# A change to a kernel

A Trainium2 kernel in Tile. Each change is traced through the code before it is run; then its result is given, and at the end why.

## The inputs

From the reference program:

~~~python
D_MODEL = 1024
BATCH = 1
SEQ = 256
DEPTH = 2
GRID_W = 64
CTX_LEN = 256
EPS = 1e-6
F32 = jnp.float32
D_MIX = D_MODEL
N_MIXERS = 4
D_GROUP = D_MIX // N_MIXERS
HY_ORDER = 2
HY_HEADS = 4
HY_SHORT = 3
HY_EMB = 33
HY_BANDS = (HY_EMB - 1) // 2
HY_FFN = 64
HY_TARGET = 1e-2
HY_FAST_PCT = 0.3
HY_SLOW_PCT = 1.5
GM_CHUNK = 128
GM_HEADS = 4
CV_WIDTH = 31
CV_GROUPS = 4
MLA_HEADS = 4
MLA_NOPE = 64
MLA_ROPE = 32
MLA_V = 64
MLA_Q_RANK = 192
MLA_KV_RANK = 128
ROPE_BASE = 10000.0
ATTN_BLOCK = 128
N_EXPERTS = 16
N_EXPERT_GROUPS = 4
EXPERTS_PER_GROUP = N_EXPERTS // N_EXPERT_GROUPS
TOP_K = 2
GROUP_SCORE_TOPK = 2
D_EXPERT = 512
HY_COLS = (HY_ORDER + 1) * D_GROUP
GM_COLS = 2 * D_GROUP
CV_COLS = 2 * D_GROUP
MQ_COLS = MLA_Q_RANK
MKV_COLS = MLA_KV_RANK + MLA_ROPE
HY_OFF = 0
GM_OFF = HY_OFF + HY_COLS
CV_OFF = GM_OFF + GM_COLS
MQ_OFF = CV_OFF + CV_COLS
MKV_OFF = MQ_OFF + MQ_COLS
IN_COLS = MKV_OFF + MKV_COLS
kernel_name = "hybrid_hymba_flow_block"
~~~

The reference program's inputs, by name, type and shape:

~~~text
x: float32 [1, 256, 1024]
c: float32 [1, 1024]
ctx: float32 [1, 256, 1024]
c_ctx: float32 [1024]
ada_w: float32 [2, 1024, 6144]
ada_b: float32 [2, 6144]
norm1_g: float32 [2, 1024]
norm2_g: float32 [2, 1024]
w_in: float32 [2, 1024, 2144]
hy_short_w: float32 [2, 3, 768]
hy_short_b: float32 [2, 768]
hy_f_w1: float32 [2, 33, 64]
hy_f_b1: float32 [2, 64]
hy_f_freq: float32 [2, 64]
hy_f_w2: float32 [2, 64, 64]
hy_f_b2: float32 [2, 64]
hy_f_w3: float32 [2, 64, 1024]
hy_bias: float32 [2, 2, 256]
gm_ln_g: float32 [2, 256]
gm_ln_b: float32 [2, 256]
gm_ws: float32 [2, 4, 128, 128]
gm_bs: float32 [2, 4, 128]
cv_dw_w: float32 [2, 31, 256]
cv_dw_b: float32 [2, 256]
cv_ln_g: float32 [2, 256]
cv_ln_b: float32 [2, 256]
mla_qa_norm: float32 [2, 192]
w_uq: float32 [2, 192, 384]
mla_kva_norm: float32 [2, 128]
w_ukv: float32 [2, 128, 512]
mix_norm_g: float32 [2, 1024]
w_out: float32 [2, 1024, 1024]
w_router: float32 [1024, 16]
router_bias: float32 [16]
exp_w_gate: float32 [2, 16, 1024, 512]
exp_w_up: float32 [2, 16, 1024, 512]
exp_w_down: float32 [2, 16, 512, 1024]
final_norm_g: float32 [1024]
~~~

## The kernel

This version passes the check below. Parts that the changes do not touch are left out, as marked.

~~~python
import math
from contextlib import ExitStack
import numpy as np
import concourse.bass as bass
import concourse.tile as tile
from concourse import mybir
from concourse._compat import with_exitstack
F32 = mybir.dt.float32
F32R = mybir.dt.float32r
I32 = mybir.dt.int32
AF = mybir.ActivationFunctionType
OP = mybir.AluOpType
AX = mybir.AxisListType
ET = mybir.EngineType
PSUM = bass.MemoryType.PSUM
DRAM = bass.MemoryType.DRAM
D = 1024
L = 256
NE = 16
EPS = 1e-6
CH = 2048
RING = 2
ARING = 3
WIDE, MOST = (3, 5), (1, 99)
BANKS = {"tp": 1, "md": 1, "pj": 2, "sc": 2, "ob": 2}
ORDER = (0, 1, 6, 7, 4, 5, 2, 3)
MANUAL = {ET.PE}
SLOTS = (24, 24)
# ... lines 29 to 35 stand in the diff
MAGIC = 12582912.0
PI_IN = 3.1415925
T_CONST, T_CONST2 = 9.0, 17.0
T_X = (14.3, 15.8, 22.0, 23.5)
T_ADA = (7.5, 13.0, 20.5, 26.0, 29.0, 32.0, 38.0, 41.0)
def _offsets(parts):
    at, out = 0, {}
    for name, n in parts:
        out[name] = (at, n)
        at += n
    return out, at
CONST, NCONST = _offsets([
    ("ident", 128), ("ones", 128), ("sel", 2), ("df", 1024),
    ("di", 1024), ("cosq", 256), ("sinq", 256), ("ktab", 512), ("upper", 128), ("gblk", 128), ("rep", 128),
    ("iota", 128), ("iota2", 256), ("slot", 3), ("spare", 1), ("tid", 4), ("stk", 16), ("wg", 4), ("low", 16), ("gsel", 2),
])
NFIRST, NLATE = CONST["df"][0], CONST["di"][0]
FCONST, NFCONST = _offsets([("kx0", 256), ("ki0", 256), ("dec", 512)])
PAR, NPAR = _offsets([
    ("hsw", 18), ("hsb", 6), ("hyb", 4), ("cvw", 62), ("cvb", 2), ("cvg", 2), ("cvl", 2),
# ... lines 56 to 63 left out
TURNS = [4 * (p % 4) + 3 - p // 4 for p in range(NE)]
class Loom:
    def __init__(self):
        self.t, self.tasks, self.events, self.spent = 0.0, [], {}, 0.0
    def add(self, gen, rank):
        self.tasks.append([rank, len(self.tasks), gen, self.t, None])
    def fire(self, name, delay=0.0):
        self.events[name] = self.t + self.spent + delay
    def run(self, until=None):
        while self.tasks and until not in self.events:
            best, soonest = None, None
            for task in self.tasks:
                at = task[3]
                if task[4] is not None:
# ... lines 78 to 80 left out
                if soonest is None or at < soonest:
                    soonest = at
                if at <= self.t + 1e-9 and (best is None or task[:2] < best[:2]):
                    best = task
            if best is None:
                assert soonest is not None, [(x[0], x[4]) for x in self.tasks]
# ... lines 87 to 100 left out
def hybrid_block_kernel(ctx: ExitStack, tc: tile.TileContext, xin, const, fconst, par, fpar, misc, fng,
                        ada, win, wout, exps, out, dump=None, upto=99):
    nc = tc.nc
    P = 128
    kc = ctx.enter_context(tc.tile_pool(name="kc", bufs=1))
    ring = ctx.enter_context(tc.tile_pool(name="ring", bufs=1))
    psp = ctx.enter_context(tc.tile_pool(name="psp", bufs=1, space=PSUM))
    drp = ctx.enter_context(tc.tile_pool(name="drp", bufs=1, space=DRAM))
    def right(name, bufs=1):
        return tc.tile_pool(name=name, bufs=bufs, side="right")
    def bank(tag="tp"):
        return psp.tile([P, 512], F32, name="b_" + tag, tag=tag, bufs=BANKS[tag])
    class Ring:
        def __init__(self, pool, size, tag=None):
            self.pool, self.size, self.tag, self.users, self.tiles = pool, size, tag, [], []
        def next(self, n, again):
            self.users.append(n)
            i = (len(self.users) - 1) % self.size
            if self.tag is None:
                return self.pool[i]
            if again and len(self.tiles) >= self.size:
                self.tiles.append(self.tiles[-self.size])
            else:
                self.tiles.append(self.pool.tile([P, CH], F32, name="w", tag=self.tag, bufs=self.size))
            return self.tiles[-1]
    class Stream:
# ... lines 127 to 132 left out
        def pump(self, most=1 << 30):
            while self.emitted < len(self.plan) and most:
# ... lines 135 to 137 left out
                for n, r in enumerate(self.rings if kind == "exp" else self.rings[:1]):
                    old = r.users[-r.size] if len(r.users) >= r.size else -1
                    turn = TURNS.index(a // 6) if kind == "exp" and not l else 0
                    if old in self.released and not (n == 0 and turn == NE - 1):
                        free.append((-1 if n == 0 else old, n))
# ... lines 143 to 146 left out
                self.loads.append((w[:, :ap.shape[1]], ap))
# ... lines 148 to 150 left out
        def take(self, *spec):
            assert self.plan[self.taken] == spec, (self.plan[self.taken], spec)
            self.taken += 1
            return self.held.pop(self.taken - 1)
# ... lines 155 to 175 left out
    for l in range(2):
        main.plan += [("win", l, q) for q in range(9)] + [("wout", l, q) for q in range(4)]
        main.plan += [("exp", l, 6 * e + q) for e in TURNS for q in range(6)]
    loom = Loom()
    def mm(out_, lhsT, rhs, **kw):
# ... lines 181 to 184 left out
        tiles = (4 if cols <= 32 else 2 if cols <= 64 else 1) if "tile_position" in kw else 1
# ... lines 186 to 190 left out
    def transpose(out_, in_, idn):
        loom.spent += 0.215
        nc.tensor.transpose(out_, in_, idn)
    def open_wide(l, size):
        pool = ctx_wide.enter_context(tc.tile_pool(name=f"wide{l}", bufs=size))
        main.rings.append(Ring(pool, size, "w"))
        if l:
            main.rings.append(Ring(ring, ARING, "m"))
# ... lines 199 to 207 left out
    def C(name, a=0, b=None):
        at, n = CONST[name]
        return cst[:, at + a:at + (n if b is None else b)]
    def MS(name, a=0, b=None):
        at, n = MISC[name]
        return msc[:, at + a:at + (n if b is None else b)]
    ident = C("ident")
    ones = C("ones")
# ... lines 216 to 219 left out
    def inv_sqrt(pool, src, n, tag):
        r = tag if pool is None else pool.tile([P] + list(src.shape[1:]), F32, name=tag)
# ... lines 222 to 226 left out
    def copy(dst, src):
        rr["n"] += 1
        if rr["n"] % 2:
            nc.scalar.activation(dst, src, AF.Copy)
        else:
            nc.vector.tensor_copy(dst, src)
    rowp = ctx.enter_context(tc.tile_pool(name="rowp", bufs=2))
    rp = ctx.enter_context(tc.tile_pool(name="rp", bufs=1))
    def mod_cols(l, a, tag="md"):
# ... lines 236 to 238 left out
        for k in range(8):
            g = k % 4
            mm(b[32 * g:32 * g + 32, :L], lhsT=sT[:, k, :], rhs=w[:, k * L:(k + 1) * L],
               start=(k < 4), stop=(k >= 4), tile_position=(0, 32 * g))
# ... lines 243 to 246 left out
        else:
            nc.scalar.activation(r, b[:, :L], AF.Copy)
        yield 1.2
        b = bank(tag)
        for q in range(2):
            mm(b[:, 2 * q:2 * q + 2], lhsT=r[:, q * P:(q + 1) * P], rhs=C("sel"), start=True, stop=True)
# ... lines 253 to 266 left out
    def bcast(v, h, c):
        b = bank("ob")
        for q in range(4):
            nc.tensor.matmul(b[:, q * P:(q + 1) * P], lhsT=v[:, 4 * h + q, c:c + 1].to_broadcast([P, P]), rhs=ident,
                             start=True, stop=True)
        return b
    hbuf = drp.tile([512, D], F32, name="hbuf")
    kbuf = drp.tile([P, 5, 512], F32, name="kbuf")
    sums = drp.tile([1280, 512], F32, name="sums")
    xres, norms = {}, []
    fcs = {}
    def spectra(l, slot, KS):
# ... lines 279 to 300 left out
        ks = [slot("ks").rearrange("p (o c) -> p o c", o=2) for _ in range(2)]
        kd = [slot("kd").rearrange("p (o c) -> p o c", o=2) for _ in range(2)]
        ka = []
        for o in range(2):
            for tt in range(2):
                b = bank("sc")
# ... lines 307 to 315 left out
                ka.append(a)
                nc.vector.tensor_tensor(ks[tt][:, o], k[:, 0], k[:, 1], op=OP.add)
                nc.gpsimd.tensor_tensor(kd[tt][:, o], k[:, 0], k[:, 1], op=OP.subtract)
# ... lines 319 to 322 left out
        nb = bank("sc")
# ... lines 324 to 330 left out
        b = bank("sc")
        for j in range(4):
            mm(b[:, j * P:(j + 1) * P], lhsT=rn4[:, j:j + 1].to_broadcast([P, P]), rhs=ident, start=True, stop=True)
        rn = slot("rn")
        nc.scalar.activation(rn, b, AF.Copy)
        yield 0.8
        def spectrum(i, mat, src):
            b = bank("sc")
# ... lines 339 to 343 left out
        for m in range(2):
            spectrum(m, lambda tt: C("df", tt * 512 + m * P, tt * 512 + (m + 1) * P), ks)
# ... lines 346 to 355 left out
    def mix(l):
        T = 4 if l == 0 else 2
        N = T * P
        S = N // L
        hp = late_ctx.enter_context(right(f"hp{l}"))
        wp = late_ctx.enter_context(right(f"wp{l}", 2))
        with ExitStack() as vctx:
# ... lines 363 to 376 left out
            if l == 0:
                for t in range(4):
                    xres[t] = xp.tile([P, D], F32, name=f"x{t}")
# ... lines 380 to 427 left out
            def norm():
# ... lines 429 to 451 left out
                for i in range(4):
                    if l == 0:
                        yield f"mod{4 + i}"
                    bs_ = []
# ... lines 456 to 493 left out
            def mm3(dst, lhs, rhs, first, last, shared=False):
                for i, (a, b_) in enumerate(((0, 0), (1, 0), (0, 1))):
                    mm(dst, lhsT=lhs[a], rhs=rhs[b_], start=first and i == 0, stop=last and i == 2,
                       skip_group_check=shared)
# ... lines 498 to 532 left out
            def short(i):
                def f(b):
# ... lines 535 to 537 left out
                    nc.scalar.activation(z, p, AF.Identity, bias=R("hsb", i, i + 1),
                                         scale=R("hsw", i * 3 + 1, i * 3 + 2))
# ... lines 540 to 630 left out
            def attention():
# ... lines 632 to 674 left out
                for m in range(2):
                    q = slot("qn")
                    copy(q[:, :N], qproj(m, N)[:, :N])
                    qn.append(q)
                    yield 0.3
                b = qproj(2, N)
                nc.vector.tensor_mul(qr[:, :L], b[:, :L], C("cosq"))
                if l == 0:
                    nc.scalar.activation(qr[:, L:], b[:, L:N], AF.Copy)
# ... lines 684 to 686 left out
                nc.vector.tensor_mul(t1[:, :L], b2[:, :L], C("sinq"))
                nc.vector.tensor_add(qr[:, :L], qr[:, :L], t1[:, :L])
                yield 1.5
                ob = [bank("ob") for _ in range(2)]
                def unit(s, h, qt):
# ... lines 692 to 694 left out
                    b = bank("sc")
# ... lines 696 to 698 left out
                    mm(b[:, :nk], lhsT=qr[32 * h:32 * h + 32, q0:q0 + P], rhs=krp[32 * h:32 * h + 32, k0:],
                       start=False, stop=True, tile_position=(32 * h, 0))
                    mx = sm.tile([P, 3], F32, name="mx", bufs=6)
# ... lines 702 to 704 left out
                    nc.scalar.activation(p[:, :nk], b[:, :nk], AF.Exp, bias=mx[:, 0:1], scale=QSCALE,
# ... lines 706 to 710 left out
                    for k in range(nk // P):
                        transpose(b[:, k * P:(k + 1) * P], p[:, k * P:(k + 1) * P], ident)
                    pT = slot("pT")
                    copy(pT[:, :nk], b[:, :nk])
                    yield 1.5
                    for k in range(nk // P):
                        kk = k0 // P + k
                        mm(ob[h // 2][64 * (h % 2):64 * (h % 2) + 64, q0:q0 + P],
                           lhsT=va[kk // 2][:, (kk % 2) * L + h * 64:(kk % 2) * L + (h + 1) * 64],
                           rhs=pT[:, k * P:(k + 1) * P], start=(k == 0), stop=(k == nk // P - 1),
                           tile_position=(0, 64 * (h % 2)))
                jobs = [(s, h, qt) for s in range(S) for h in range(4) for qt in range(2)]
                live = []
                while jobs or live:
                    if jobs and len(live) < 2:
                        live.append([unit(*jobs.pop(0)), loom.t])
# ... lines 727 to 738 left out
                for i in range(2):
                    y = slot("ya")
                    copy(y[:, :N], ob[i][:, :N])
                    ya.append(y)
# ... lines 743 to 745 left out
            def hyena():
# ... lines 747 to 749 left out
                for o in range(2):
                    u = []
                    for tt in range(2):
                        b = bank()
                        for s in range(S):
                            for i in range(2):
                                transpose(b[:, s * L + i * P:s * L + (i + 1) * P],
                                          cur[i][:, s * L + tt * P:s * L + (tt + 1) * P], ident)
                        t_ = slot("u")
                        copy(t_[:, :N], b[:, :N])
                        u.append(t_)
                    yield 1.2
                    Y = {}
                    def KB(i):
                        return KS[i][:, o * L:(o + 1) * L][:, None, :].to_broadcast([P, S, L])
                    for m in range(2):
                        U = []
                        for f in (m, 2 + m):
                            b = bank("sc")
                            for tt in range(2):
                                mm(b[:, :N], lhsT=C("df", tt * 512 + f * P, tt * 512 + (f + 1) * P),
                                   rhs=u[tt][:, :N], start=(tt == 0), stop=(tt == 1))
                            U.append(b)
                        kr, ki, kx = KB(m), KB(2 + m), KB(m if m else 4)
                        for dst, ka, kb, sign in ((m, kr, ki, OP.subtract), (2 + m, ki, kx, OP.add)):
# ... lines 775 to 786 left out
                    for i in range(2):
                        b = bank("sc")
                        for s in range(S):
                            for j, m in enumerate((0, 2, 1, 3)):
                                mm(b[:, s * L:(s + 1) * L], lhsT=Y[m][:, s * L + i * P:s * L + (i + 1) * P],
                                   rhs=C("di", m * L, (m + 1) * L), start=(j == 0), stop=(j == 3))
# ... lines 793 to 799 left out
            def conv_out(i):
# ... lines 801 to 803 left out
                mm(b[:, :N], lhsT=C("gblk"), rhs=a, start=True, stop=True)
# ... lines 805 to 809 left out
                for t in range(T):
                    mm(b[:, 2 * t:2 * t + 2], lhsT=sq[:, t * P:(t + 1) * P], rhs=C("gsel"), start=True, stop=True)
# ... lines 812 to 817 left out
                for t in range(T):
                    mm(b[:, t * P:(t + 1) * P], lhsT=rx[:, t].rearrange("p g c -> p (g c)"), rhs=ident,
                       start=True, stop=True)
                nc.vector.tensor_mul(a, a, b[:, :N])
                nc.scalar.activation(a, a, AF.Silu, bias=R("cvl", i, i + 1), scale=R("cvg", i, i + 1))
# ... lines 823 to 828 left out
            def spatial():
                yield "gv1"
                vn = []
                for m in range(T // 2):
                    v2 = slot("vn")
                    nc.scalar.activation(v2, vb[m], AF.Gelu_apprx_tanh)
                    for t in range(2):
# ... lines 836 to 841 left out
                        nc.vector.tensor_scalar(v, v, mv[:, 0:1], r, op0=OP.subtract, op1=OP.mult)
                        nc.vector.tensor_tensor(v, v, R("glg"), op=OP.mult)
                        nc.vector.tensor_tensor(v, v, R("glb"), op=OP.add)
                    vn.append(v2)
# ... lines 846 to 848 left out
                gs = [bank("pj") for _ in range(2)]
                for t in range(T):
                    for h in range(4):
                        mm(gs[h // 2][64 * (h % 2):64 * (h % 2) + 64, t * P:(t + 1) * P],
                           lhsT=vn[t // 2][:, (t % 2) * L + h * 64:(t % 2) * L + (h + 1) * 64],
                           rhs=R("ws", h * P, (h + 1) * P), start=True, stop=True, tile_position=(0, 64 * (h % 2)))
# ... lines 855 to 862 left out
            def group(g, ys):
                r = yield from tok_inv([[(y, P, N) for y in ys]], L, "ry")
                b = tok_bcast(r, 0, N)
                for i in range(2):
                    if dump is not None:
                        dump(f"raw{l}_{g}_{i}", ys[i][:, :N])
# ... lines 869 to 886 left out
            with tc.manual_schedule(engines=MANUAL):
                loom.run("h")
            with tc.manual_schedule(engines={ET.PE}):
# ... lines 890 to 899 left out
            for k in ORDER:
                y = ys32[k]
                nc.scalar.activation(yh[:, k, :N], y[:, :N], AF.Copy)
                nc.vector.tensor_tensor(yl[:, k, :N], y[:, :N], yh[:, k, :N].bitcast(F32), op=OP.subtract)
            vctx.close()
            hx = hf = None
            if l:
                hp2 = ctx_wide.enter_context(tc.tile_pool(name="hx", bufs=1))
                hx = [hp2.tile([P, T, D], F32R, name=n) for n in ("hxh", "hxl")]
                hx.append(hp2.tile([P, T, 4, BLK], F32R, name="ohf"))
                hf2 = hp.tile([P, 2, CH], F32, name="hf2", tag="hl")
                hf = hf2[:, 0].rearrange("p (t d) -> p t d", t=T)
            def spare():
                main.rings.append(Ring(wp, 2, "ws"))
                for tag in ("hh", "hl")[:2 - l]:
                    w2 = hp.tile([P, 2, CH], F32, name="w2", tag=tag)
                    main.rings.append(Ring([w2[:, 0], w2[:, 1]], 2))
                main.pump(MOST[l])
            if l:
                at = CONST["df"][0]
                main.rings.append(Ring([hf2[:, 1], cst[:, at:at + CH]], 2))
            wide = open_wide(l, WIDE[l])
            if l == 0:
                hx = wide.tile([P, 2, CH], F32, name="hold", bufs=1)
            with tc.manual_schedule(engines={ET.PE, ET.Pool}):
                return project(l, T, S, yh, yl, split, mm3, hx, hf, hp, spare)
    def four_onehots(dst, pd, g):
        for t in range(dst.shape[1]):
            nc.vector.tensor_tensor(dst[:, t], C("iota")[:, None, :BLK].to_broadcast([P, 4, BLK]),
                                    pd[:, t].rearrange("p (i r) -> p i r", r=4)[:, :, 3 - g:4 - g].to_broadcast([P, 4, BLK]),
                                    op=OP.is_equal)
    def four_fetch(dst, hx, oh, parts):
        T = oh.shape[1]
        for q in parts:
            b = bank("ob")
            for k in range(2):
                at = (2 * q + k) * P
                for i in range(2 * T):
                    nc.tensor.matmul(b[:, k * 256:(k + 1) * 256], lhsT=hx[i % 2][:, i // 2, at:at + P],
                                     rhs=oh[:, i // 2].rearrange("p i s -> p (i s)"), start=(i == 0), stop=(i == 2 * T - 1))
            copy(dst[q // 2][:, q % 2 * 2:q % 2 * 2 + 2].rearrange("p k i s -> p (k i s)"), b)
    def project(l, T, S, yh, yl, split, mm3, hx, hf, hp, spare):
        N = T * P
        V = nc.vector
        with ExitStack() as pctx:
            sb = pctx.enter_context(right(f"sb{l}"))
            ar = sb.tile([P, 8, 2], F32, name="ar")
# ... lines 947 to 950 left out
            wra = sb.tile([P, S, 8, 32], F32, name="wra")
            sw = sb.tile([P, S, 16], F32, name="sw")
            b = bank()
            for c in range(S):
                V.tensor_tensor(wra[:, c], wr, ar[:, :, c:c + 1].to_broadcast([P, 8, 32]), op=OP.mult)
                for k in range(8):
                    nc.tensor.matmul(b[:, c * 16:(c + 1) * 16], lhsT=mT[l][:, 3, k, c:c + 1].to_broadcast([P, P]),
                                     rhs=wr[:, k, :16], start=(k == 0), stop=(k == 7))
            V.tensor_copy(sw.rearrange("p c e -> p (c e)"), b[:, :16 * S])
            a2, s2 = [[hx[:, i, c * D:(c + 1) * D] if l == 0 else xres[2 + i] for c in range(S)] for i in range(2)]
            ssq = sb.tile([P, T, 4], F32, name="ssq")
            lg = bank("md")
            if hf is None:
                hf = sb.tile([P, T, D], F32, name="hf")
            def remaining():
                for a in (ada_first + ada_rest)[24 - KEEP:]:
                    yield from mod_cols(1, a, "pj")
                    yield
                main.rings.append(Ring(ring, ARING, "m"))
                main.pump()
            late_mods = remaining() if l == 0 else iter(())
# ... lines 972 to 978 stand in the diff
                    V.tensor_mul(o, bs_[t // 2][:, (t % 2) * L:(t % 2 + 1) * L], g1[:, t // 2])
                    (nc.gpsimd if t % 2 and q < 3 else V).tensor_tensor(xres[t][:, qs], xres[t][:, qs], o, op=OP.add)
                    nc.scalar.activation(sb.tile([P, L], F32, name="junk"), xres[t][:, qs], AF.Square,
# ... lines 982 to 1005 stand in the diff
                for c in range(S):
                    for j in range(2):
                        at = c * L + j * P
                        nc.tensor.matmul(b[:, at:at + P], lhsT=mT[l][:, 2, 2 * q + j, c:c + 1].to_broadcast([P, P]),
                                         rhs=ident, start=True, stop=True)
# ... lines 1011 to 1016 stand in the diff
                        ts_ = slice(t * P, (t + 1) * P)
# ... lines 1018 to 1048 stand in the diff
                                 start=True, stop=True)
            for t in range(T):
# ... lines 1051 to 1069 stand in the diff
            above, tied = rt("above", 64), rt("tied", 64)
            for dst, op in ((above, OP.is_gt), (tied, OP.is_equal)):
                V.tensor_tensor(dst.rearrange("p t (g i j) -> p (t g) i j", i=4, j=4),
                                q4[:, :, None, :].to_broadcast([P, 4 * T, 4, 4]),
                                q4[:, :, :, None].to_broadcast([P, 4 * T, 4, 4]), op=op)
            V.tensor_tensor(tied.rearrange("p t (g m) -> p (t g) m", m=16), tied.rearrange("p t (g m) -> p (t g) m", m=16),
                            C("low")[:, None, :].to_broadcast([P, 4 * T, 16]), op=OP.mult)
            V.tensor_tensor(above, above, tied, op=OP.add)
            rank, top, gs = rt("rank", 16), rt("top", 16), rt("gs", 4)
            V.tensor_reduce(rank.rearrange("p t e -> p (t e)"), above.rearrange("p t (m j) -> p (t m) j", j=4),
                            axis=AX.X, op=OP.add)
            V.scalar_tensor_tensor(top, rank, 2.0, sel, op0=OP.is_lt, op1=OP.mult)
            V.tensor_reduce(gs.rearrange("p t g -> p (t g)"), top.rearrange("p t (g e) -> p (t g) e", e=4),
                            axis=AX.X, op=OP.add)
            red, mg = rt("red", 1), rt("mg", 4)
            V.tensor_reduce(red, gs, axis=AX.X, op=OP.max)
            V.tensor_tensor(mg, gs, red.to_broadcast([P, T, 4]), op=OP.is_equal)
            V.tensor_tensor(mg, mg, C("wg")[:, None, :].to_broadcast([P, T, 4]), op=OP.mult)
            V.tensor_reduce(red, mg, axis=AX.X, op=OP.max)
            V.tensor_tensor(mg, mg, red.to_broadcast([P, T, 4]), op=OP.is_equal)
            oh = [rt("oh1", 16), rt("oh2", 16)]
            M = rt("M", 16)
            for dst, at, op in ((M, 2.0, OP.is_lt), (oh[0], 0.0, OP.is_equal), (oh[1], 1.0, OP.is_equal)):
                V.scalar_tensor_tensor(dst.rearrange("p t (g e) -> p (t g) e", e=4),
                                       rank.rearrange("p t (g e) -> p (t g) e", e=4), at,
                                       mg.rearrange("p t g -> p (t g)")[:, :, None].to_broadcast([P, 4 * T, 4]),
                                       op0=op, op1=OP.mult)
            b = bank()
            Mf = M.rearrange("p t e -> p (t e)")
            nc.tensor.matmul(b[:, :T * 16], lhsT=C("upper"), rhs=Mf, start=True, stop=False)
# ... lines 1100 to 1106 stand in the diff
                V.tensor_reduce(gw[:, :, k:k + 1], tmp, axis=AX.X, op=OP.add)
            V.tensor_tensor(red, gw[:, :, 0:1], gw[:, :, 1:2], op=OP.add)
            V.reciprocal(red, red)
            V.tensor_tensor(gw, gw, red.to_broadcast([P, T, 2]), op=OP.mult)
            rk = []
            tid = C("tid")[:, :T]
            for k in range(2):
                r = rt(f"rk{k}", 2 - l, 16, pool=rp)
                V.tensor_tensor(r[:, :, 0], oh[k], gw[:, :, k:k + 1].to_broadcast([P, T, 16]), op=OP.mult)
# ... lines 1116 to 1144 stand in the diff
                    q = sb.tile([P, P], F32, name="q1h", tag="q1h", bufs=4)
                    V.tensor_scalar(q, C("iota"), pk[:, t, k:k + 1], None, op0=OP.is_equal)
                    nc.tensor.matmul(b[:, :16 * (2 - l)], lhsT=q, rhs=rk[k][:, t].rearrange("p a e -> p (a e)"),
                                     start=(t == 0 and k == 0), stop=(t == T - 1 and k == 1))
            idx = rp.tile([P, 17], I32, name="idx", tag="idx")
            if l == 0:
                to_index(idx[:, :16], b[:, 16:32], P, 16, sb)
                V.tensor_copy(idx[:BLK, 16:17], idx[BLK:, TURNS[0]:TURNS[0] + 1])
            gc = rp.tile([P, 2, 16], F32, name="gc", tag="gc")
            V.tensor_copy(gc[BLK:, 0], b[:BLK, :16])
            V.tensor_copy(gc[BLK:, 1], b[BLK:, :16])
            h0 = None
            if l == 0:
                h0 = rp.tile([P, 8, BLK], F32, name="h0", tag="h0")
                for j in range(2):
                    b = bank("ob")
                    r = slice(64 * j, 64 * j + 64)
                    for k in range(4):
                        nc.tensor.transpose(b[:, k * BLK:(k + 1) * BLK], g[r, k * P:(k + 1) * P], ident[r, r])
                    copy(h0[:, 4 * j:4 * j + 4].rearrange("p k s -> p (k s)"), b[:, :4 * BLK])
            b2 = bank()
            for t in range(T):
                nc.tensor.matmul(b2[:, :16], lhsT=ones, rhs=M[:, t], start=(t == 0), stop=(t == T - 1))
            cnt = rp.tile([P, 16], I32, name="cnt", tag="cnt")
            V.tensor_copy(cnt, b2[:, :16])
            if dump is not None:
                dump(f"sc{l}", sc.rearrange("p t e -> p (t e)"))
                dump(f"gw{l}", gw.rearrange("p t e -> p (t e)"))
                dump(f"M{l}", Mf)
        return dict(cnt=cnt, idx=idx, gc=gc, pd=pd, pk=pk, rk=rk, hx=hx, h0=h0, hp=hp)
    def to_index(dst, src, n, w, pool):
        e = pool.tile([P, w], F32, name="ixe")
        nc.vector.tensor_scalar(e[:n], src, 0.0, 1e6, op0=OP.is_equal, op1=OP.mult)
        nc.vector.scalar_tensor_tensor(dst, src, -1.0, e[:n], op0=OP.add, op1=OP.add)
    sT = kc.tile([P, 8, 32], F32, name="sT")
    xp = ctx.enter_context(tc.tile_pool(name="xp", bufs=1))
    def moe(l, cnt, idx, gc, pd, pk, rk, hx, h0, hp):
        T = 4 if l == 0 else 2
        N = T * P
        S = N // L
        V = nc.vector
        with ExitStack() as mctx:
            ep = mctx.enter_context(right(f"ep{l}"))
            ew = mctx.enter_context(right(f"ew{l}", 2))
# ... lines 1189 to 1198 left out
            AT = [rowp.tile([P, 4, 64], F32, name="rows") for _ in range(2)]
            OT = [ew.tile([P, N], F32R, name=f"ohT{i}", bufs=1) for i in range(2 + l)]
            ST = [[ew.tile([P, 512], F32R, name=f"st{i}{h}", bufs=1) for h in range(2)] for i in range(2 * l)]
            if l == 0:
# ... lines 1203 to 1207 left out
                for o in OT:
                    nc.scalar.activation(o.rearrange("p (a b) -> p a b", b=P), C("iota")[:, None, :].to_broadcast([P, 4, P]),
                                         AF.Copy, scale=0.0)
            pdT = ew.tile([16, N], F32R, name="pdT", bufs=1)
            pick = ew.tile([16, 16], F32R, name="pick", bufs=1)
            nc.scalar.activation(pick, ident[:16, :16], AF.Copy)
            b = bank()
            for t in range(T):
                nc.tensor.transpose(b[:16, t * P:(t + 1) * P], pd[:, t], ident)
            nc.scalar.activation(pdT, b[:16, :N], AF.Copy)
            def half_rows(ix, n, w, name):
                f = ew.tile([P, w], F32, name="rwf", tag="rwf" + name)
                V.tensor_scalar(f[:n], ix, C("spare")[:n], 2.0, op0=OP.min, op1=OP.mult)
                rows = []
                for i in range(n // BLK):
# ... lines 1223 to 1225 left out
                    rows.append(r)
# ... lines 1227 to 1233 left out
            def fill(g, ix):
                nc.gpsimd.indirect_dma_start(out=g, out_offset=None, in_=hbuf[:, :],
                                             in_offset=bass.IndirectOffsetOnAxis(ap=ix, axis=0),
                                             bounds_check=N - 1, oob_is_err=False)
            def count(e):
                return nc.values_load(cnt[0:1, e:e + 1], engines=[ET.Pool], min_val=0, max_val=N)
            def gather(p):
                e = TURNS[p]
                with tc.If(count(e) > BLK) as branch:
                    fill(G[p % 2], idx[:, e:e + 1])
                with branch.Else():
                    fill(G[p % 2][:BLK], idx[:BLK, e:e + 1])
            if l == 0:
                rows = half_rows(idx[:, :16], P, 16, "s")
                fill(G[1], idx[:, TURNS[1]:TURNS[1] + 1])
                with tc.If(count(TURNS[0]) > BLK):
                    fill(X[BLK:], idx[:BLK, 16:17])
                gather(2)
                main.rings.append(Ring([hx[:, 0], hx[:, 1]], 2))
# ... lines 1253 to 1256 left out
            def gates():
                b = bank("ob")
                for h in range(2):
                    for q in range(4):
                        nc.tensor.matmul(b[64 * h:64 * h + 64, q * P:(q + 1) * P],
                                         lhsT=mT[l][:, 5, 4 * h + q, 0:1].to_broadcast([P, 64]), rhs=ident,
                                         start=True, stop=True, tile_position=(0, 64 * h))
                V.tensor_copy(g2f, b)
            def onehot(e, cols, off=None, name=None, into=None):
                qs = []
                for t in range(T):
                    q = into[t] if into else ew.tile([P, cols.shape[1]], F32R, name=f"{name}{t}", bufs=1)
                    if off is None:
                        V.tensor_scalar(q, cols, pd[:, t, e:e + 1], None, op0=OP.is_equal)
                    else:
                        V.tensor_scalar(q, cols, off, pd[:, t, e:e + 1], op0=OP.add, op1=OP.is_equal)
                    qs.append(q)
                return qs
            def to_slots(h, b):
                copy(h.rearrange("p k s -> p (k s)"), b)
            def fetch(oh):
                h = rp.tile([P, 8, BLK], F32, name="hO", tag="h0")
                for j in range(4):
                    b = bank("ob")
                    for k in range(2):
                        at = (2 * j + k) * P
                        for i in range(2 * T):
                            nc.tensor.matmul(b[:, k * 256:(k + 1) * 256], lhsT=hx[i % 2][:, i // 2, at:at + P],
                                             rhs=oh[i // 2], start=(i == 0), stop=(i == 2 * T - 1))
                    copy(h[:, 2 * j:2 * j + 2], b.rearrange("p (k s) -> p k s", s=256)[:, :, :BLK])
                return h
            def turn(g, s0, n, part=None, h=None, tag="ob", b=None):
                if h is None:
                    h = rp.tile([P, 8, n], F32, name="hO", tag="h0")
                step = 512 // n
                for j in range(0, 8, step) if part is None else [4 * part]:
                    b = bank(tag) if b is None else b
                    for k in range(step):
                        nc.tensor.transpose(b[:, k * n:(k + 1) * n], g[s0:s0 + n, (j + k) * P:(j + k + 1) * P],
                                            ident[s0:s0 + n, s0:s0 + n])
                    if part is None:
                        to_slots(h[:, j:j + step], b)
                    else:
                        nc.scalar.activation(h[:, j:j + step].rearrange("p k s -> p (k s)"), b, AF.Copy)
                return h
            def mm_in(w, h, s0=0, tag="pj", between=None, b=None, ks=range(8)):
                b = bank(tag) if b is None else b
                for k in ks:
                    if between:
                        between(k)
                    for j in range(2):
                        at = (k % 2) * D + j * 512
                        x = h[k // 4][:, k % 4] if isinstance(h, list) else h[:, k, s0:s0 + BLK]
                        nc.tensor.matmul(b[64 * j:64 * j + 64], lhsT=x,
                                         rhs=w[k // 2][:, at:at + 512],
                                         start=(k == 0), stop=(k == 7), tile_position=(0, 64 * j))
# ... lines 1313 to 1317 left out
            def spin(a, aT):
                b = bank()
                for f in range(4):
                    nc.tensor.transpose(b[:, f * 64:(f + 1) * 64], a[64:, f * P:(f + 1) * P], ident[64:, 64:])
                nc.scalar.activation(aT.rearrange("p f s -> p (f s)"), b[:, :256], AF.Copy)
                return aT
            def mm_out(w, aT, b=None, between=None):
                b = bank("ob") if b is None else b
                for f in range(4):
                    if between:
                        between(f)
                    for j in range(2):
                        at = (f % 2) * D + j * 512
                        nc.tensor.matmul(b[64 * j:64 * j + 64], lhsT=aT[:, f, :], rhs=w[4 + f // 2][:, at:at + 512],
                                         start=(f == 0), stop=(f == 3), tile_position=(0, 64 * j))
                return b
            def where(e, o, slot, tag="tp", b=None):
                b = bank(tag) if b is None else b
                nc.tensor.matmul(b[:, :N], lhsT=pick[:, e:e + 1].to_broadcast([16, P]), rhs=pdT, start=True, stop=True)
                V.tensor_scalar(o, b[:, :N], slot, None, op0=OP.is_equal)
                return o
            def parts(b, st):
# ... lines 1340 to 1342 left out
                for h in range(2):
                    a, o = slice(64 * h, 64 * h + 64), slice(64 - 64 * h, 128 - 64 * h)
                    nc.scalar.activation(st[h][a], b[a], AF.Copy)
                    V.tensor_tensor(st[h][o], b[a], st[h][a].bitcast(F32), op=OP.subtract)
                return st
            def add(*blocks, only=None, last=False, banks=None):
                for t in range(T) if only is None else only:
                    for h in range(2):
                        cs = slice(h * 512, (h + 1) * 512)
                        b = banks[h] if banks else bank("ob")
# ... lines 1353 to 1355 left out
                        if last:
                            pool = h and t < T - 1
                            y = AM[2] if pool and t % 2 == 0 else HE[1].rearrange("p k s -> p (k s)")[:, cs]
                            V.tensor_mul(y, b, g2[t // 2][:, cs])
                            (nc.gpsimd if pool else V).tensor_tensor(xres[t][:, cs], xres[t][:, cs], y, op=OP.add)
                        else:
                            y = xres[t] if l else ACC[t]
                            V.tensor_tensor(y[:, cs], b, y[:, cs], op=OP.add)
            def block(e, w, h, gate, slot, a, aT, st, o, last=False, row=None):
                if row is None:
                    where(e, o, slot)
                b = mm_out(w, spin(act(mm_in(w, h, tag="md" if l else "tp"), gate, a), aT), bank("ob"))
                if row is None:
# ... lines 1369 to 1371 left out
            def overflow(e, w, cv, start, *temp, last=False, into=None):
                off = ew.tile([P, 1], F32, name="off", tag="off")
                V.memset(off, float(start))
                def another():
                    b = bank()
                    for t in range(T):
                        for k in range(2):
                            q = ew.tile([P, P], F32, name="q1h", tag="q1h", bufs=1 if l else 4)
                            V.tensor_scalar(q, C("iota2", 0, P), off, pk[:, t, k:k + 1], op0=OP.add, op1=OP.is_equal)
# ... lines 1381 to 1385 left out
                    V.tensor_tensor(at, off, C("slot", 0, 1), op=OP.add)
                    if l:
                        hh = fetch(onehot(e, C("iota2"), off, into=into))
                    else:
                        ix = ew.tile([BLK, 1], I32, name="ixo", tag="ixo")
                        to_index(ix, b[:BLK, 1:2], BLK, 1, ew)
                        fill(X[:BLK], ix)
# ... lines 1393 to 1404 left out
            def third():
                p3 = ew.tile([P, 4, 2], F32, name="p3", tag="p3", bufs=1)[:, :T]
                V.tensor_scalar(p3, pk, float(-P), None, op0=OP.add)
                b = bank()
                for t in range(T):
                    for k in range(2):
                        yield
                        q = ew.tile([P, P], F32, name="q1h", tag="q1h", bufs=4)
                        V.tensor_scalar(q[:, :BLK], C("iota", 0, BLK), p3[:, t, k:k + 1], None, op0=OP.is_equal)
# ... lines 1414 to 1420 left out
            PE_ = {ET.PE}
            engs = [ET.PE, ET.DVE, ET.Activation, ET.Pool, ET.SP]
            w = aT = owed = None
            def turn_0(p, e, cv, w, b0):
# ... lines 1425 to 1429 left out
                if start:
                    more = third()
                    b0 = mm_in(w, h0, between=lambda k: k > 2 and (next(more, None), next(more, None)))
                    b = bank("ob")
                    for k in range(8):
                        nc.tensor.transpose(b[:, k * BLK:(k + 1) * BLK], X[BLK:, k * P:(k + 1) * P], ident[BLK:, BLK:])
# ... lines 1436 to 1439 left out
                if last:
                    ST.append([ew.tile([P, 512], F32R, name=f"st{h}", tag="y") for h in range(2)])
# ... lines 1442 to 1444 left out
                    for i in range(2):
                        nc.scalar.activation(more[i].rearrange("p (a b) -> p a b", b=P), C("iota")[:, None, :].to_broadcast([P, 4, P]),
                                             AF.Copy, scale=0.0)
                    more = more, OT[1]
                temp = AM[1], AT[1], more[0], OT[1]
                with tc.If(count(e) > P):
                    fill(X[:BLK], ix3[:, e:e + 1])
# ... lines 1452 to 1666 left out
    with tc.tile_pool(name="fin", bufs=2) as fp:
# ... lines 1668 to 1728 left out
    put("iota2", np.tile(np.arange(128) % 64, (128, 2)) + 64 * (np.arange(256) >= 128))
# ... lines 1730 to 1824 left out
def kernel(**inputs):
# ... lines 1826 to 1832 left out
    for name in _INS:
        v = packed[name]
        arrays[f"in_{name}_dram"] = v
        args.append(nc.dram_tensor(f"in_{name}_dram", v.shape, _mybir.dt.from_np(v.dtype), kind="ExternalInput").ap())
    args.append(nc.dram_tensor("out_0_dram", (1, L, D), F32, kind="ExternalOutput").ap())
# ... lines 1838 to 1841 left out
~~~

## The check

Each version is built for the chip and then run in the instruction-level simulator with its race detector on. The run must end, and the outputs must be finite and agree with the reference within bounds. A version can fail by a data race, a semaphore race, a deadlock, NaN or inf, wrong values, a read of memory that it has not written, or a refusal by the build. The simulator fills memory that was never written with NaN and refuses most reads of bytes that still belong to an earlier tile. Tile gives a tile its slot at its first write; tiles of one tag take their slots in the order in which the code first writes them, while other ready work may be reordered; a deadlock over slots is found when the kernel is built.

## Change 1, to the kernel above

~~~diff
--- before.py
+++ after.py
@@ -29,7 +29,6 @@
 BLK = 64
 HEAD = 2
 KEEP = 2
-FILL = (0, 0, 2, 9)
 QSCALE = 1.0 / math.sqrt(96.0)
 TWO_PI_HI = 6.28125
 TWO_PI_LO = 2.0 * math.pi - 6.28125
@@ -972,7 +971,7 @@
             def fill(n=1):
                 for _ in range(n):
                     next(late_mods, None)
-            def after(q, bs_, g1):
+            def residual(q, bs_, g1):
                 qs = slice(q * L, (q + 1) * L)
                 for t in range(T):
                     o = sb.tile([P, L], F32, name="o", bufs=2)
@@ -982,24 +981,30 @@
                                          accum_out=ssq[:, t, q:q + 1])
                 for t in range(T):
                     nc.gpsimd.tensor_tensor(hf[:, t, qs], xres[t][:, qs], a2[t // 2][:, qs], op=OP.mult)
-                for j in range(2):
-                    k = 2 * q + j
-                    b = bank("ob")
-                    for t in range(T):
-                        nc.tensor.transpose(b[:, t * P:(t + 1) * P], xres[t][:, k * P:(k + 1) * P], ident)
-                    hk = sb.tile([P, N], F32, name="hk", tag="hk", bufs=2)
-                    V.tensor_copy(hk, b[:, :N]) if q == 3 else copy(hk, b[:, :N])
-                    g = 32 * (k % 4)
-                    for c in range(S):
-                        cs = slice(c * L, (c + 1) * L)
-                        nc.tensor.matmul(lg[g:g + 32, cs], lhsT=wra[:, c, k, :], rhs=hk[:, cs],
-                                         start=(k < 4 and c == 0), stop=(k >= 4 and c == S - 1), tile_position=(0, g),
-                                         skip_group_check=True)
+            def turned(k):
+                b = bank("ob")
+                for t in range(T):
+                    nc.tensor.transpose(b[:, t * P:(t + 1) * P], xres[t][:, k * P:(k + 1) * P], ident)
+                hk = sb.tile([P, N], F32, name="hk", tag="hk", bufs=2)
+                if k == 6:
+                    V.tensor_copy(hk, b[:, :N])
+                elif k == 7:
+                    nc.scalar.activation(hk, b[:, :N], AF.Copy)
+                else:
+                    copy(hk, b[:, :N])
+                return hk
+            def logits(k, hk):
+                g = 32 * (k % 4)
+                for c in range(S):
+                    cs = slice(c * L, (c + 1) * L)
+                    nc.tensor.matmul(lg[g:g + 32, cs], lhsT=wra[:, c, k, :], rhs=hk[:, cs],
+                                     start=(k < 4 and c == 0), stop=(k >= 4 and c == S - 1), tile_position=(0, g),
+                                     skip_group_check=True)
             def rt(name, *shape, pool=sb):
                 return pool.tile([P, 4] + list(shape), F32, name=name, tag=name)[:, :T]
-            late = None
             for q in range(4):
                 w = main.take("wout", l, q)
+                hks = []
                 bs_ = [bank(("pj", "sc")[q % 2]) for _ in range(T // 2)]
                 g1 = sb.tile([P, S, L], F32, name="g1", bufs=2)
                 b = bank()
@@ -1011,6 +1016,12 @@
                 copy(g1.rearrange("p c d -> p (c d)"), b[:, :S * L])
                 pieces = [split(w[:, kh * D:(kh + 1) * D]) for kh in range(2)]
                 for j, kk in enumerate(ORDER):
+                    if q and j in (4, 5):
+                        hk = turned(2 * q + j - 6)
+                    if q and j in (5, 6):
+                        logits(2 * q + j - 7, hks.pop(0))
+                    if q and j in (4, 5):
+                        hks.append(hk)
                     wh, wl = pieces[kk // 4]
                     ks = slice((kk % 4) * L, (kk % 4 + 1) * L)
                     for t in range(T):
@@ -1018,31 +1029,41 @@
                         mm3(bs_[t // 2][:, (t % 2) * L:(t % 2 + 1) * L], (yh[:, kk, ts_], yl[:, kk, ts_]),
                             (wh[:, ks], wl[:, ks]), j == 0 and t % 2 == 0, j == 7 and t % 2 == 1, True)
                 main.done()
-                if late:
-                    after(*late)
-                late = q, bs_, g1
                 if q < 2:
                     for c in range(S):
                         copy(a2[c][:, q * 512:(q + 1) * 512], bcast(ar, q, c))
                         copy(s2[c][:, q * 512:(q + 1) * 512], bcast(mT[l][:, 3], q, c))
+                if q < 3:
+                    residual(q, bs_, g1)
             spare()
             sc = rt("sc", 16)
             nc.scalar.activation(sc[:, 0, 0:1], half, AF.Sigmoid)
+            pctx.enter_context(tc.manual_schedule(engines={ET.PE, ET.Pool, ET.DVE, ET.Activation}))
             fill(1)
-            after(*late)
-            fill(FILL[0])
+            residual(q, bs_, g1)
             if dump is not None:
                 for t in range(T):
                     dump(f"xmid{l}_{t}", xres[t])
+            hks = [turned(6), turned(7)]
             ss = rt("ss2")
             V.tensor_reduce(ss, ssq, axis=AX.X, op=OP.add)
             r2 = inv_sqrt(sb, ss, D, "r2")
+            for j in range(2):
+                logits(6 + j, hks[j])
             lgs = sb.tile([P, N], F32, name="lgs", tag="hk", bufs=2)
-            i = V.tensor_copy(lgs, lg[:, :N])
-            if l:
-                with tc.issue_after(i.ins):
-                    V.scalar_tensor_tensor(hf[:, 0], hf[:, 0], r2[:, 0:1], s2[0], op0=OP.mult, op1=OP.add)
-            fill(FILL[1])
+            nc.scalar.activation(lgs, lg[:, :N], AF.Copy)
+            def normed(t):
+                V.scalar_tensor_tensor(hf[:, t], hf[:, t], r2[:, t:t + 1], s2[t // 2], op0=OP.mult, op1=OP.add)
+                if l == 0:
+                    nc.sync.dma_start(hbuf[t * P:(t + 1) * P, :], hf[:, t])
+                else:
+                    nc.scalar.activation(hx[0][:, t], hf[:, t], AF.Copy)
+                if dump is not None:
+                    dump(f"hf{l}_{t}", hf[:, t])
+            def rest_of(t):
+                V.tensor_tensor(hx[1][:, t], hf[:, t], hx[0][:, t].bitcast(F32), op=OP.subtract)
+            normed(0)
+            normed(1)
             b = bank()
             for t in range(T):
                 nc.tensor.matmul(b[:, t * 16:(t + 1) * 16], lhsT=lgs[:, t * P:(t + 1) * P], rhs=C("stk"),
@@ -1051,19 +1072,9 @@
                 V.scalar_tensor_tensor(sc[:, t], b[:, t * 16:(t + 1) * 16], r2[:, t:t + 1], sw[:, t // 2],
                                        op0=OP.mult, op1=OP.add)
             nc.scalar.activation(sc, sc, AF.Sigmoid)
-            fill(FILL[2])
-            for t in range(T):
-                if t or l == 0:
-                    nc.scalar.activation(hf[:, t], hf[:, t], AF.Copy, scale=r2[:, t:t + 1])
-                    nc.gpsimd.tensor_tensor(hf[:, t], hf[:, t], s2[t // 2], op=OP.add)
-                if l == 0:
-                    nc.sync.dma_start(hbuf[t * P:(t + 1) * P, :], hf[:, t])
-            for t in range(T):
-                if l:
-                    nc.scalar.activation(hx[0][:, t], hf[:, t], AF.Copy)
-                    nc.gpsimd.tensor_tensor(hx[1][:, t], hf[:, t], hx[0][:, t].bitcast(F32), op=OP.subtract)
-                if dump is not None:
-                    dump(f"hf{l}_{t}", hf[:, t])
+            fill(2)
+            if l:
+                rest_of(0)
             sel = rt("sel", 16)
             V.tensor_tensor(sel, sc, MS("rb")[:, None, :].to_broadcast([P, T, 16]), op=OP.add)
             q4 = sel.rearrange("p t (g e) -> p (t g) e", e=4)
@@ -1100,7 +1111,26 @@
             for d in range(1, T):
                 nc.tensor.matmul(b[:, d * 16:T * 16], lhsT=ones, rhs=Mf[:, :(T - d) * 16], start=False,
                                  stop=(d == T - 1))
-            fill(FILL[3])
+            pd, pos = rt("pd", 16, pool=rp), rt("pos", 16)
+            V.tensor_scalar(pd, M, 1.0, 1e6, op0=OP.subtract, op1=OP.mult)
+            if l:
+                rest_of(1)
+            else:
+                normed(2)
+                normed(3)
+            bv = b[:, :T * 16].rearrange("p (t e) -> p t e", e=16)
+            V.tensor_tensor(pd, pd, bv, op=OP.add)
+            if l:
+                hx.insert(2, hf.rearrange("p t (k i s) -> p (t k) i s", i=4, s=BLK))
+                four_onehots(hx[3], pd, 0)
+            else:
+                bf = bank("sc")
+                for t in range(T):
+                    oh0 = sb.tile([P, BLK], F32, name="oh0", bufs=3)
+                    V.tensor_scalar(oh0, C("iota2", 0, BLK), pd[:, t, TURNS[0]:TURNS[0] + 1], None, op0=OP.is_equal)
+                    for j in range(2):
+                        nc.tensor.matmul(bf[64 * j:64 * j + 64], lhsT=oh0, rhs=hf[:, t, j * 512:(j + 1) * 512],
+                                         start=(t == 0), stop=(t == T - 1), tile_position=(0, 64 * j))
             tmp, gw = rt("tmp", 16), rt("gw", 2)
             for k in range(2):
                 V.tensor_tensor(tmp, oh[k], sc, op=OP.mult)
@@ -1116,29 +1146,16 @@
                 if l == 0:
                     nc.gpsimd.tensor_tensor(r[:, :, 1], oh[k], tid[:, :, None].to_broadcast([P, T, 16]), op=OP.mult)
                 rk.append(r)
-            pd, pos = rt("pd", 16, pool=rp), rt("pos", 16)
-            V.tensor_scalar(pd, M, 1.0, 1e6, op0=OP.subtract, op1=OP.mult)
-            bv = b[:, :T * 16].rearrange("p (t e) -> p t e", e=16)
-            V.tensor_tensor(pd, pd, bv, op=OP.add)
-            if l:
-                hx.insert(2, hf.rearrange("p t (k i s) -> p (t k) i s", i=4, s=BLK))
-                four_onehots(hx[3], pd, 0)
-                four_fetch([hx[2][:, :4], hx[2][:, 4:]], hx, hx[3], range(4))
-            else:
-                bf = bank("sc")
-                for t in range(T):
-                    q = sb.tile([P, BLK], F32, name="oh0", bufs=3)
-                    V.tensor_scalar(q, C("iota2", 0, BLK), pd[:, t, TURNS[0]:TURNS[0] + 1], None, op0=OP.is_equal)
-                    for j in range(2):
-                        nc.tensor.matmul(bf[64 * j:64 * j + 64], lhsT=q, rhs=hf[:, t, j * 512:(j + 1) * 512],
-                                         start=(t == 0), stop=(t == T - 1), tile_position=(0, 64 * j))
             pk = rt("pk", 2, pool=rp)
             for k in range(2):
                 V.tensor_tensor(tmp, oh[k], bv, op=OP.mult)
                 V.tensor_reduce(pk[:, :, k:k + 1], tmp, axis=AX.X, op=OP.add)
-            if l == 0:
+            if l:
+                four_fetch([hx[2][:, :4], hx[2][:, 4:]], hx, hx[3], range(4))
+            else:
                 g = sb.tile([P, 512], F32, name="g0", tag="hk", bufs=2)
                 nc.scalar.activation(g, bf, AF.Copy)
+            fill(9)
             b = bank()
             for t in range(T):
                 for k in range(2):
~~~

### Trace

1. Hunks in order.
   - The constant `FILL` goes.
   - `after` becomes `residual`, with the transposes and router matmuls split into `turned(k)` (tag "ob" bank, tag "hk" tile) and `logits(k, hk)` (bank `lg`).
   - `late` goes; `hks` and calls at j = 4, 5, 6 are added.
   - `residual` runs at the end of each trip q < 3, and for q = 3 after the loop.
   - A `manual_schedule` over PE, Pool, DVE and Activation is entered on `pctx`.
   - `lgs` is evacuated by ScalarE; `normed` and `rest_of` replace the old hf loops.
   - `fill` calls move.
   - `pd`, the one-hots and the `bf` matmuls move up; `four_fetch` and `fill(9)` move down.

2. Index runs of the new calls.
   - q = 0: the guard `if q and` skips everything.
   - q = 1: j = 4 gives `turned(0)`, appended. j = 5 gives `turned(1)`, then `logits(0, pop)`, then the append. j = 6 gives `logits(1, pop)`.
   - q = 2 gives k = 2, 3. q = 3 gives k = 4, 5. After the loop come k = 6, 7.
   - Each k occurs once, with its own hk, and `hks` is empty at each trip's end.

3. Are the xres columns that `turned` reads already updated? `turned(2q-2)` and `turned(2q-1)` read columns (q-1)·256 to q·256. `residual(q-1)` ran at the end of the trip before. For k = 6, 7 the columns are 768 to 1024, and `residual(q, bs_, g1)` with q = 3 precedes. The loop variable q still holds 3 there, since the lines between bind `sc` but not q; `bs_` and `g1` are the last trip's.

4. Is a2 written before `residual` reads it, now that `residual` runs one trip earlier?
   - At q = 0 `copy(a2[c][:, q * 512:(q + 1) * 512], ...)` writes columns 0 to 511, and `residual(0)` comes after it and reads 0 to 255.
   - `residual(1)` reads 256 to 511. q = 1 writes 512 to 1023, and `residual(2)` and `residual(3)` read from there.
   - s2 is complete after q = 1, long before `normed`.

5. Accumulation in `lg`.
   - k = 0 to 3 start quadrants 0, 32, 64, 96, each with c = 0 only; c = 1 lands on cleared bits and overwrites. k = 4 to 7 accumulate.
   - The order of k is unchanged, and the interleaved mm3 groups write pj or sc banks. The Trainium skill's PSUM page says a first matmul clears only its own bank and the quadrants written, so these groups cannot disturb one another.
   - No other "md" bank is taken in the printed span: `mod_cols(1, a, "pj")` names pj.

6. Could slots form a cycle, now that four engines keep program order? In this straight code a tile blocks for ever only if a later first write of its tag precedes one of its own accesses in program order, or is made by an instruction that also reads it.
   - hk, 2 slots: hk6 and hk7 are both read by `logits` before `lgs` is written; `lgs` is read by the "stk" matmuls before `g` is written. In the loop, at j = 5 of a trip, hk(2q-1) is the second live tile; the next trip's hk comes after both logits.
   - ob, 2 banks: each `turned` evacuates its own bank before returning; `bcast` is followed by its copy.
   - pj and sc, l = 0: q = 0 takes both pj banks, read by `residual(0)`; q = 2 takes them again after that. q = 1 and q = 3 do the same with sc. `fill(1)` needs pj after `residual(2)` has read it. `bf` takes sc after `residual(3)`.
   - g1, 2 slots: each is consumed inside its own trip except the last. "o" and "junk" are written and read in one iteration.

7. The tp bank has one buffer and `bv` now has a longer stretch of code over it.
   - It is filled by the "upper" and ones matmuls, then read by the `pd` add and by `V.tensor_tensor(tmp, oh[k], bv, op=OP.mult)`.
   - In between stand `normed(2)`, `normed(3)`, `bf` (sc), the one-hots and the rk writes; none takes `bank()`.
   - `four_fetch` takes ob, and `fill(9)` takes pj and comes after the pk loop. The next `b = bank()` follows `fill(9)`. The name b is not rebound earlier, and the one-hot tile is now `oh0`.

8. Is the number of `fill` steps preserved? Old: 1 + 0 + 0 + 2 + 9 = 12. New: 1 + 2 + 9 = 12. The generator therefore reaches the same point, its closing `main.pump()` included, before the pool closes. For l = 1 it is an empty iterator.

9. `normed`.
   - The old arithmetic was hf·r2, then + s2. The new instruction is one `scalar_tensor_tensor` with a [P, 1] scalar, in place at the same element positions, all operands in SBUF starting at partition 0; no quadrants differ.
   - For l = 0, t = 0, 1 run early and t = 2, 3 later, before `bf` reads `hf[:, t, ...]` for t = 0 to 3. All four hbuf rows are written by DMA. The gathers in `moe` come later in the code and read the tracked tile `hbuf`.
   - For l = 1, T = 2, so `normed(0)` and `normed(1)` cover hf and `hx[0]`.

10. For l = 1 is `hx[1]` complete and hf unharmed?
    - `rest_of(0)` follows the Sigmoid, and `rest_of(1)` follows the first pd write.
    - `hx.insert(2, ...)` comes after both, so indices 0 and 1 still name hxh and hxl, and `hx[3]` is ohf.
    - `four_fetch` writes through `hx[2]`, which is hf's own memory. That is a write after read against both `rest_of` calls and the `hx[0]` copies, all earlier in the code and tracked by Tile. The one-hots are written before the fetch.
    - VectorE writing an F32R tile already occurs in the kernel for `yl`.

11. `pd` chain: M − 1, times 1e6, then + bv gives the slot for chosen tokens and about −1e6 elsewhere. M is written before. The rp tag "pd" keeps one tile per layer; layer 0's last reader is in `moe(0)`, before layer 1's first write.

12. Does hf's earlier first write matter? For l = 1 hf is `hf2`, tag "hl", and yl's tag is in unseen lines. Before the change Pool wrote hf in `after(0)`, before the q = 2 matmuls. If yl held that slot, `after(1)`'s transposes would have stood behind the blocked Pool queue and ahead of the q = 3 matmuls that free yl, a cycle the passing build would have shown. Writing at the end of q = 0 adds no new dependence.

13. Engine legality: ScalarE reads `lg` from PSUM into SBUF, which is allowed; no GpSimd operand is in PSUM; PSUM writes remain matmuls and transposes. `lgs` and `hk` keep their shapes, and no tile grows.

14. The nested `manual_schedule` sits inside the `{ET.PE, ET.Pool}` one and is closed with `pctx`. Whether the builder accepts nesting is not shown; the printed lines give no refusal. `FILL` has no remaining printed use.

15. Weighing: no fault was found. The riskiest new access is `four_fetch` overwriting hf, closed by `rest_of(1)` standing before `hx.insert(2, ...)`. Next is the long-lived `bv` bank, closed by `fill(9)` and the next `bank()` standing after the pk loop. What remains is the nested scheduling context. The forecast is that the version will pass.

Verdict before the run: it passes the check (chance of passing: 85 in 100).

### Result

The version passed the check. It also gave the right result on a Trainium2 chip.

## Why change 1 passed

A near version read memory that it had not written, or went out of bounds:

~~~text
RuntimeError: Attempt to read data for sbuf tensor hold_2709 (id: 369) accessed memory that's uninitialized
~~~

From that version to this one:

~~~diff
--- before.py
+++ after.py
@@ -1030,10 +1030,10 @@
                             (wh[:, ks], wl[:, ks]), j == 0 and t % 2 == 0, j == 7 and t % 2 == 1, True)
                 main.done()
-                if q < 3:
-                    residual(q, bs_, g1)
                 if q < 2:
                     for c in range(S):
                         copy(a2[c][:, q * 512:(q + 1) * 512], bcast(ar, q, c))
                         copy(s2[c][:, q * 512:(q + 1) * 512], bcast(mT[l][:, 3], q, c))
+                if q < 3:
+                    residual(q, bs_, g1)
             spare()
             sc = rt("sc", 16)
~~~

The place that could most easily have broken is the modulation operand of `residual`. Change 1 calls it at the end of trip q, whereas `after` ran one trip late. Its Pool line reads `a2[t // 2][:, qs]`. For l = 0, `a2` is a view of `hx[:, 0, ...]`, the tile named "hold".

At q = 0 the read needs columns 0 to 255. They are first written in that same trip, by `copy(a2[c][:, q * 512:(q + 1) * 512], bcast(ar, q, c))`, covering 0 to 511. This version places `if q < 3: residual(q, bs_, g1)` after that loop. Trip 1 fills 512 to 1023 before `residual(2)` and `residual(3)`.

The near version differs only in calling `residual` first. There `residual(0)` reads bytes nobody has written; its message names "hold_2709". The tile is certain. The reading line is not named, but in `residual` only this multiply reads that tile. Later trips would be covered in that order too.

The deciding rule, from the code order and the message: in straight code like this, Tile by itself draws a read-after-write dependence only from a write that the code places before the read. For l = 1, `a2` is `xres[2]`, so the near order would read old rows there (not run).

The trace in hindsight. Step 4 decided it: it asked exactly whether `a2` is written before the earlier read and closed it with the copy at q = 0. Step 15 nevertheless names `four_fetch` overwriting hf as "The riskiest new access"; the version before the change already had that overwrite, so it is not new, and the near run shows that the `a2` read fails if its order is wrong. Step 6 says that "junk" is written and read in one iteration; the printed line only writes it, which leaves the slot argument unharmed. Step 9 slips in "All four hbuf rows are written": `hbuf[t * P:(t + 1) * P, :]` gives four blocks of 128, so 512 rows. The remaining counts hold, 12 `fill` steps on both sides included.

Step 8's claim that `main.pump()` is reached rests on the left-out body of `mod_cols`; equal counts show only the same point. Step 12 reasons around yl's unseen tag from the passing build. The result settles the nested `manual_schedule` of step 14 and the slot orders of step 6.

To carry over. When a consumer that ran one trip late is moved into its own trip, check for the first trip which operands are filled in that same trip, and that the call stands after those writes.
